# A change to a kernel

A Trainium2 kernel in Tile for eight cores. Each change is traced through the code before it is run; then its result is given, and at the end why.

## The inputs

From the reference program:

~~~python
D_MODEL = 1024
BATCH = 1
SEQ = 1024
DEPTH = 1
N_MEM = 256
D_FF = 2816
D_POOL = 512
POOL_WINDOWS = (2, 4, 8, 16)
N_POOL_GROUPS = len(POOL_WINDOWS)
POOL_GROUP = D_POOL // N_POOL_GROUPS
D_SSM = 256
SSM_GROUP = 16
N_SSM_GROUPS = D_SSM // SSM_GROUP
SSM_STATE = 64
N_XHEADS = 4
XHEAD_DIM = D_MODEL // N_XHEADS
D_IN = D_POOL + D_SSM + 2 * D_MODEL
EPS = 1e-6
kernel_name = "hybrid_pool_s5_gated_encoder_layer"
~~~

The reference program's inputs, by name, type and shape, before any split over the cores:

~~~text
x: bfloat16 [1, 1024, 1024]
mem: bfloat16 [1, 256, 1024]
ffn1_norm: bfloat16 [1, 1024]
ffn1_w_gate: bfloat16 [1, 1024, 2816]
ffn1_w_up: bfloat16 [1, 1024, 2816]
ffn1_w_down: bfloat16 [1, 2816, 1024]
mix_norm: bfloat16 [1, 1024]
w_in: bfloat16 [1, 1024, 2816]
pool_w: bfloat16 [1, 4, 128, 128]
pool_scale: bfloat16 [1, 512]
w_pool_proj: bfloat16 [1, 512, 1024]
ssm_a_re: bfloat16 [1, 2, 16, 64]
ssm_a_im: bfloat16 [1, 2, 16, 64]
ssm_log_dt: bfloat16 [1, 2, 16]
ssm_b_re: bfloat16 [1, 2, 16, 64, 16]
ssm_b_im: bfloat16 [1, 2, 16, 64, 16]
ssm_c_re: bfloat16 [1, 2, 16, 16, 64]
ssm_c_im: bfloat16 [1, 2, 16, 16, 64]
ssm_d: bfloat16 [1, 256]
w_glu_val: bfloat16 [1, 256, 1024]
w_glu_gate: bfloat16 [1, 256, 1024]
w_mix_out: bfloat16 [1, 1024, 1024]
xattn_norm: bfloat16 [1, 1024]
mem_norm: bfloat16 [1, 1024]
w_q: bfloat16 [1, 1024, 1024]
w_kv: bfloat16 [1, 1024, 2048]
w_xo: bfloat16 [1, 1024, 1024]
ffn2_norm: bfloat16 [1, 1024]
ffn2_w_gate: bfloat16 [1, 1024, 2816]
ffn2_w_up: bfloat16 [1, 1024, 2816]
ffn2_w_down: bfloat16 [1, 2816, 1024]
final_norm: bfloat16 [1024]
~~~

## The kernel

This version passes the check below. Parts that the changes do not touch are left out, as marked.

~~~python
import contextlib
import math
import concourse.bass as bass
from concourse import mybir
from concourse.libnrt import ArmIdentity, get_dma_mask_from_physical
from concourse.replica_groups import get_hbm_peer
F32 = mybir.dt.float32
BF16 = mybir.dt.bfloat16
F16 = mybir.dt.float16
AF = mybir.ActivationFunctionType
ALU = mybir.AluOpType
AX = mybir.AxisListType
ALL = [list(range(8))]
C8 = ("core_a", "core_b", "hbm")
P = 128
D = 1024
FF = 1408
FFB = [(0, 512), (512, 512), (1024, 384)]
EPS = 1e-6
WINDOWS = (2, 4, 8, 16)
T = 8
NCH = 128
MAGIC = 12582912.0
SYNC = mybir.DependencyInfo(mybir.DependencyClass.Sync, mybir.DependencyReason.DATA)
# ... lines 25 to 42 left out
def kernel(tc, ins, outs):
    nc = tc.nc
    out = outs[0]
    V, S, G, PE, SY = nc.vector, nc.scalar, nc.gpsimd, nc.tensor, nc.sync
    with tc.sbuf_pool(name="wts", bufs=1) as wp, tc.sbuf_pool(name="cst", bufs=1) as cp, \
# ... lines 48 to 51 left out
        def load(dst, src, depth=2):
            d = SY.dma_start(out=dst, in_=src)
            if len(bulk) >= depth:
                tc.add_manual_dep(d.ins, bulk[-depth].ins.name, SYNC, reason="shallow DMA queue")
            bulk.append(d)
        x_par = op_.tile([P, D], BF16, tag="s1", name="x_par")
        x_own = op_.tile([P, D], BF16, tag="x1", name="x_own")
        spid = SY.partition_id()
        def load_x(t, r):
            SY.dma_start(out=t[:], in_=ins["x"][0, bass.ds(r, P), :].rearrange("(c j) d -> j c d", j=8))
        rows = cp.tile([8, P], BF16, name="rows")
        rowsa = cp.tile([8, P], BF16, name="rowsa")
        rows2 = cp.tile([36, P], BF16, name="rows2")
        load_x(x_par, ((spid + 1) % 2) * P)
        load_x(x_own, (spid % 2) * P)
        def wtile(tag, k, n):
            return wp.tile([P, k, n], BF16, tag=tag, name=f"w_{tag}")
        def wsrc(src):
            return src.rearrange("(k p) n -> p k n", p=P)
        def load_w(tag, src, k, n, depth=2):
            t = wtile(tag, k, n)
            load(t[:], wsrc(src), depth)
            return t
        def load_ffn(pre, tags, ctags, depth, mid=None):
            g, u, d = [], [], []
            for i, (o, n) in enumerate(FFB):
                for l, nm, tag in ((g, "_w_gate", tags[2 * i]), (u, "_w_up", tags[2 * i + 1])):
# ... lines 79 to 90 left out
                    else:
                        l.append(load_w(tag, src, 8, n, depth))
            for i, (k0, kn) in enumerate([(0, 4), (4, 4), (8, 3)]):
                d.append(load_w(ctags[i], ins[pre + "_w_down"][0, k0 * P:(k0 + kn) * P, :], kn, D))
            return g, u, d
        w1 = load_ffn("ffn1", ["A0", "A1", "A2", "A3", "A4", "A5"], ["C0", "C1", "C2"], 4, True)
        for h in range(2):
            S.dma_start(out=rowsa[0:4, h * 64:(h + 1) * 64], in_=ins["ssm_a_re"][0].rearrange("d g p -> (d g) p"))
            S.dma_start(out=rowsa[4:8, h * 64:(h + 1) * 64], in_=ins["ssm_a_im"][0].rearrange("d g p -> (d g) p"))
        pidt = cp.tile([P, 8], F32, name="pidt")
        pidf = cp.tile([P, 1], F32, name="pidf")
        base = cp.tile([P, 1], F32, name="base")
        tcol = kp.tile([P, P], F32, tag="dg", name="tcol")
        tloc = op_.tile([P, P], F32, tag="cg", name="tloc")
        hio = cp.tile([P, 1], mybir.dt.int32, name="hio")
        hi8 = cp.tile([P, 1], mybir.dt.int32, name="hi8")
        hp = cp.tile([P, 1], F32, name="hp")
        h8 = cp.tile([P, 1], F32, name="h8")
        pj, pc = (cp.tile([P, 1], mybir.dt.int32, name=n) for n in ("pj", "pc"))
        pjf, pcf = (cp.tile([P, 1], F32, name=n) for n in ("pjf", "pcf"))
        dloc = kp.tile([P, P], F32, tag="dg", name="dloc")
        htok = cp.tile([P, 1], F32, name="htok")
        dhal = op_.tile([P, P], F32, tag="sgm", name="dhal")
        own = cp.tile([P, 1], F32, name="own")
        own2 = cp.tile([P, 1], F32, name="own2")
        band = cp.tile([P, 4, P], F16, name="band")
        bandh = cp.tile([P, 4, P], F16, name="bandh")
        ptok = cp.tile([P, 1], F32, name="ptok")
        icnt = cp.tile([P, 4], F32, name="icnt")
        ilo = cp.tile([P, 4], F32, name="ilo")
# ... lines 121 to 124 left out
        idf = cp.tile([P, P], F32, name="idf")
        V.memset(idf[:], 0.0)
        onesb = op_.tile([P, 256], BF16, tag="gst", name="onesb")
        V.memset(onesb[:], 1.0)
        nhalf = cp.tile([P, 1], F32, name="nhalf")
        V.memset(nhalf[:], -0.5)
        eps = cp.tile([P, 1], F32, name="eps")
        V.memset(eps[:], EPS)
        onesf = cp.tile([P, P], F32, name="onesf")
# ... lines 134 to 136 left out
        ld = cp.tile([P, 4], BF16, name="ld")
        G.dma_start(out=ld[:], in_=ins["ssm_log_dt"][0].rearrange("d g -> (d g)").partition_broadcast(P))
        idb = cp.tile([P, P], BF16, name="idb")
        V.tensor_copy(out=idb[:], in_=idf[:])
        idh = cp.tile([P, P], F16, name="idh")
        V.tensor_copy(out=idh[:], in_=idf[:])
        b1 = cp.tile([P, 4, 16], BF16, name="b1")
        b2 = cp.tile([P, 4, 16], BF16, name="b2")
        crow = cp.tile([P, P], BF16, name="crow")
        dsk = cp.tile([16, 2], BF16, name="dsk")
        memt = op_.tile([P, 2, D], BF16, tag="m4", name="memt")
# ... lines 148 to 154 left out
        def small_loads():
            for i, n in enumerate(["mix_norm", "xattn_norm", "ffn2_norm", "mem_norm"]):
                G.dma_start(out=rows2[i * 8:(i + 1) * 8, :], in_=ins[n][0, :].rearrange("(k p) -> k p", p=P))
            G.dma_start(out=rows2[32:36, :], in_=ins["pool_scale"][0, :].rearrange("(k p) -> k p", p=P))
            G.dma_start(out=memt[:], in_=ins["mem"][0].rearrange("(m p) d -> p m d", p=P))
            G.dma_start(out=dsk[:], in_=ins["ssm_d"][0, :].rearrange("(g h) -> h g", h=16))
        def tps(dt=BF16):
            return pt.tile([P, 1024], dt, tag="tp", name="tp")
        class two:
            def __init__(self, name):
                self.t = [pp.tile([P, 512], F32, tag="gu", name=name) for _ in range(2)]
            def __getitem__(self, i):
                return self.t[i[1]][(i[0], *i[2:])]
        def bc(ap, n):
            return ap.unsqueeze(2).broadcast_to([ap.shape[0], ap.shape[1], n])
        def mean_square(srcs, name):
            junk = op_.tile([P, D], BF16, tag="junk", name="junk")
            ss = cp.tile([P, 4], F32, name=name + "_ss")
            pre = eps
            for i, src in enumerate(srcs):
                S.activation(out=junk[:, 0:src.shape[1]], in_=src, func=AF.Square, scale=D ** -0.5,
                             accum_out=ss[:, i:i + 1])
                if i + 1 < len(srcs):
                    pre2 = cp.tile([P, 1], F32, name=f"{name}_pre{i}")
# ... lines 179 to 181 left out
            ms = cp.tile([P, 1], F32, name=name + "_ms")
            V.tensor_tensor(out=ms[:], in0=ss[:, n:n + 1], in1=pre[:], op=ALU.add)
            return ms
        def rstd(srcs, name):
            ms = mean_square(srcs, name)
            r = cp.tile([P, 1], F32, name=name + "_r")
            G.tensor_tensor(out=r[:], in0=ms[:], in1=nhalf[:], op=ALU.pow)
            return r
        def transpose_gain(src, gain, dst, acts=False):
            ps = tps(src.dtype)
            ident = idh if src.dtype == F16 else idb
            for k in range(8):
                PE.transpose(ps[:, k * P:(k + 1) * P], src[:, k * P:(k + 1) * P], ident[:])
            for h in range(2):
                pv = ps[:].rearrange("p (k t) -> p k t", k=8)[:, 4 * h:4 * h + 4, :]
                o = dst[:, 4 * h:4 * h + 4, :]
                if gain is None:
                    (S.copy if acts and h else V.tensor_copy)(out=o, in_=pv)
                else:
                    V.tensor_tensor(out=o, in0=pv, in1=bc(gain[:, 4 * h:4 * h + 4], P), op=ALU.mult)
        def keep_warm(bank, n):
            for _ in range(n):
                PE.matmul(bank, lhsT=idh[:], rhs=band[:].rearrange("p g t -> p (g t)"), start=True, stop=True)
        def tr_half(src, h, gain, dst, act=False):
            tp = tps(src.dtype)
            ident = idh if src.dtype == F16 else idb
            for k in range(4):
                PE.transpose(tp[:, k * P:(k + 1) * P], src[:, (4 * h + k) * P:(4 * h + k + 1) * P], ident[:])
            pv = tp[:, 0:512].rearrange("p (k t) -> p k t", k=4)
            o = dst[:, 4 * h:4 * h + 4, :]
            if gain is None:
                (S.copy if act else V.tensor_copy)(out=o, in_=pv)
            elif act:
                for k in range(4):
                    S.activation(out=o[:, k, :], in_=pv[:, k, :], func=AF.Copy, scale=gain[:, 4 * h + k:4 * h + k + 1])
            else:
                V.tensor_tensor(out=o, in0=pv, in1=bc(gain[:, 4 * h:4 * h + 4], P), op=ALU.mult)
        def pump(gen, budget):
            while budget > 0:
                cost = next(gen, "stop")
                if cost == "stop":
                    return
                budget -= cost
        class Ffn:
            def __init__(self, w, pump):
                self.w, self.late, self.pump = w, [], pump
            def unit(self, b, hT, r, hidT, mid=None, ps=None):
                o, n = FFB[b]
# ... lines 230 to 235 left out
                if mid:
                    mid()
                if self.pump:
                    self.pump()
                self.up(b, ps, r, self.gate(b, ps, r), hidT)
            def gate(self, b, ps, r):
                n = FFB[b][1]
                sg = kp.tile([P, 512], F32, tag="sg", name="sg")
                S.activation(out=sg[:, 0:n], in_=ps[:, 0, 0:n], func=AF.Silu, scale=r)
                return sg
            def up(self, b, ps, r, sg, hidT):
                o, n = FFB[b]
                hid = kp.tile([P, 512], BF16, tag="hid", name="hid")
                V.scalar_tensor_tensor(out=hid[:, 0:n], in0=ps[:, 1, 0:n], scalar=r, in1=sg[:, 0:n],
                                       op0=ALU.mult, op1=ALU.mult)
                self.late.append((o, n, hid, hidT))
            def flush(self):
                for o, n, hid, hidT in self.late:
                    tp = tps()
                    for i in range(n // P):
                        PE.transpose(tp[:, i * P:(i + 1) * P], hid[:, i * P:(i + 1) * P], idb[:])
                    (S.copy if self.pump else V.tensor_copy)(
                        out=hidT[:, o // P:(o + n) // P, :], in_=tp[:, 0:n].rearrange("p (k t) -> p k t", t=P))
                self.late = []
        def ffn_down(w, hidT, js=(0, 1), ps=None, mid=None, late=None):
            ps = ps or two("dn")
            for j in js:
                for kk in range(11):
                    if late and j == 0 and kk == 8:
                        late()
                    PE.matmul(ps[:, j, :], lhsT=hidT[:, kk, :], rhs=w[2][kk // 4][:, kk % 4, j * 512:(j + 1) * 512],
                              start=(kk == 0), stop=(kk == 10))
                if mid:
                    mid(j, ps)
            return ps
        rcv1 = op_.tile([P, D], BF16, name="rcv1")
        rcv2 = op_.tile([P, D], BF16, name="rcv2")
        pkr = op_.tile([P, 1026], BF16, name="pkr")
        kT = op_.tile([P, 8, 256], F16, name="kT")
        vv = op_.tile([P, 2, 8, P], BF16, name="vv")
        X = op_.tile([P, 2, 8, 16], BF16, name="X")
        halo = op_.tile([P, 512], F16, name="halo")
        yT = op_.tile([P, 2, 8, 16], BF16, name="yT")
        cc = body.enter_context(tc.collective(
            replica_groups=ALL, shared_outs=[t[:] for t in (rcv1, rcv2, pkr, kT, vv, X, halo, yT)], sems=7))
        sem_p1, sem_kv, sem_x, sem_h, sem_y, sem_p2, sem_p3 = cc.sems
        def pair_send(dst, src, sem):
            for arm in tc.SwitchCoreId([mybir.EngineType.Pool], n=128):
                peer = get_hbm_peer(arm.pa)
                cc.remote_dma(dst, src, remote_sem=sem, pid=peer.peer_pid, routing_id=peer.peer_routing_id,
                              dma_engine_mask=peer.peer_dma_mask)
        def pair_wait(dst, sem):
            cc.wait_inc(sem, 16, acquire=[dst])
        chip = [ArmIdentity(k, n=128) for k in range(128)]
        def to_first(cg, parts, before_last):
            done = cg.sems[len(parts)]
            for arm in tc.SwitchCoreId([mybir.EngineType.Pool], n=128):
                peers = chip[int(arm) // 8 * 8:int(arm) // 8 * 8 + 8]
                (first,) = [a for a in peers if a.logical % 8 == 0]
                mask = {a.logical % 8: get_dma_mask_from_physical(int(a), int(first)) for a in peers}
                rank = arm.logical % 8
                if rank:
                    for i, (dst, src, sem) in enumerate(parts):
                        if i + 1 == len(parts):
                            before_last()
                        cg.remote_dma(dst[:, rank], src, remote_sem=sem, pid=first.pa.pnc, local_sem=done,
                                      routing_id=first.pa.rid, dma_engine_mask=mask[rank])
                    cg.wait_inc(done, len(parts) * bin(mask[rank]).count("1"), block_collective=True,
                                acquire_for_writing=[src for _, src, _ in parts])
                else:
                    cg.wait_entry_barrier(synchronizes=[dst for dst, _, _ in parts])
                    before_last()
                    for dst, _, sem in parts:
                        cg.wait_inc(sem, sum(bin(mask[r]).count("1") for r in range(1, 8)), acquire=[dst])
        cols = cp.tile([P, 8], F32, name="cols")
        colsa = cp.tile([P, 8], F32, name="colsa")
        a_re, a_im = colsa[:, 0:4], colsa[:, 4:8]
        def small_rows(dst, src):
            gps = tps()
            PE.transpose(gps[:, 0:8], src[:], idb[0:8, 0:8])
            V.tensor_copy(out=dst[:], in_=gps[:, 0:8])
        warm = pp.tile([P, 512], F32, tag="gu", name="warm")
        for _ in range(22):
            PE.matmul(warm[:, 0:256], lhsT=onesb[:, 0:P], rhs=onesb[:], start=True, stop=True)
        V.tensor_copy(out=pidf[:], in_=pidt[:, bass.ds(V.partition_id(), 1)])
        V.tensor_scalar_mul(out=base[:], in0=pidf[:], scalar1=128.0)
        V.tensor_scalar(out=hi8[:], in0=hio[:], scalar1=7, scalar2=None, op0=ALU.bitwise_and)
        V.tensor_copy(out=hp[:], in_=hio[:])
        V.tensor_copy(out=h8[:], in_=hi8[:])
        V.tensor_scalar(out=pj[:], in0=hio[:], scalar1=4, scalar2=None, op0=ALU.logical_shift_right)
        V.tensor_scalar(out=pc[:], in0=hio[:], scalar1=15, scalar2=None, op0=ALU.bitwise_and)
        V.tensor_copy(out=pjf[:], in_=pj[:])
        V.tensor_copy(out=pcf[:], in_=pc[:])
        V.scalar_tensor_tensor(out=pjf[:], in0=pcf[:], scalar=8.0, in1=pjf[:], op0=ALU.mult, op1=ALU.add)
        V.tensor_scalar_mul(out=htok[:], in0=hp[:], scalar1=16.0)
        V.scalar_tensor_tensor(out=htok[:], in0=h8[:], scalar=-15.0, in1=htok[:], op0=ALU.mult, op1=ALU.add)
        V.tensor_scalar(out=htok[64:128], in0=htok[64:128], scalar1=-904.0, scalar2=None, op0=ALU.add)
        V.tensor_tensor(out=own[:], in0=htok[:], in1=base[:], op=ALU.subtract)
        V.tensor_scalar(out=own2[:], in0=own[:], scalar1=0.0, scalar2=None, op0=ALU.is_ge)
        V.tensor_scalar(out=own[:], in0=own[:], scalar1=128.0, scalar2=None, op0=ALU.is_lt)
        V.tensor_tensor(out=own[:], in0=own[:], in1=own2[:], op=ALU.mult)
        V.tensor_scalar_mul(out=own[:], in0=own[:], scalar1=1.0e6)
        small_rows(cols, rows)
        xs = {"p": x_par, "o": x_own}
        xT = {n: op_.tile([P, 8, P], F16, tag="xT" + n, name="xT" + n) for n in "po"}
        for n in "po":
            transpose_gain(xs[n], cols, xT[n])
        r0 = {n: rstd([xs[n][:]], "r0" + n) for n in "po"}
        small_rows(colsa, rowsa)
        hid1 = {n: op_.tile([P, 11, P], BF16, tag="hidT" + n, name="hidT" + n) for n in "po"}
        st = {}
        def ssm_tables():
            def tmp(shape, tag):
                return kp.tile(shape, F32, tag=tag, name=tag)
            def small(name, shape=(P, 4)):
                return cp.tile(list(shape), F32, name=name)
            iot = cp.tile([P, 129], F32, name="iot")
            G.iota(iot[:], pattern=[[1, 129]], base=0, channel_multiplier=0, allow_small_or_imprecise_dtypes=True)
            yield 0.00
            dt = small("dt")
            S.activation(out=dt[:], in_=ld[:], func=AF.Exp)
            yield 0.00
            zr = small("zr")
            V.tensor_tensor(out=zr[:], in0=dt[:], in1=a_re, op=ALU.mult)
            yield 0.12
            tht = small("tht")
            V.tensor_tensor(out=tht[:], in0=dt[:], in1=a_im, op=ALU.mult)
            yield 0.12
            mg = cp.tile([P, 4, 9], F32, name="mg")
            i9 = iot[:, 0:9].unsqueeze(1).broadcast_to([P, 4, 9])
            V.tensor_tensor(out=mg[:], in0=i9, in1=bc(zr[:], 9), op=ALU.mult)
            yield 0.12
            S.activation(out=mg[:], in_=mg[:], func=AF.Exp)
            yield 0.00
            th = small("th")
            S.activation(out=th[:], in_=zr[:], func=AF.Tanh, scale=0.5)
            yield 0.00
            f1 = small("f1")
            V.tensor_scalar_mul(out=f1[:], in0=tht[:], scalar1=1.0 / (2 * math.pi))
            yield 0.12
            def reduce_turns(x, t):
                V.tensor_scalar(out=t, in0=x, scalar1=MAGIC, scalar2=MAGIC, op0=ALU.add, op1=ALU.subtract)
                V.tensor_tensor(out=x, in0=x, in1=t, op=ALU.subtract)
            rt = small("rt")
            reduce_turns(f1[:], rt[:])
            yield 0.12
            def sincos(ang, sn, cs, t):
                S.activation(out=sn, in_=ang, func=AF.Sin, scale=2 * math.pi)
                V.tensor_scalar(out=ang, in0=ang, scalar1=0.25, scalar2=None, op0=ALU.add)
                reduce_turns(ang, t)
                S.activation(out=cs, in_=ang, func=AF.Sin, scale=2 * math.pi)
            ang = cp.tile([P, 4, 9], F32, name="ang")
            V.tensor_tensor(out=ang[:], in0=i9, in1=bc(f1[:], 9), op=ALU.mult)
            yield 0.12
            at = cp.tile([P, 4, 9], F32, name="at")
            reduce_turns(ang[:], at[:])
            yield 0.12
            f8 = small("f8")
            V.tensor_copy(out=f8[:], in_=ang[:, :, 8])
            yield 0.12
            sn = cp.tile([P, 4, 9], F32, name="sn")
            cs = cp.tile([P, 4, 9], F32, name="cs")
            sincos(ang[:], sn[:], cs[:], at[:])
            yield 0.12
            sh = small("sh")
            S.activation(out=sh[:], in_=f1[:], func=AF.Sin, scale=math.pi)
            yield 0.00
            em1 = small("em1")
            V.scalar_tensor_tensor(out=em1[:], in0=mg[:, :, 1], scalar=1.0, in1=th[:], op0=ALU.add, op1=ALU.mult)
            yield 0.12
            nr = small("nr")
            V.tensor_tensor(out=nr[:], in0=em1[:], in1=cs[:, :, 1], op=ALU.mult)
            yield 0.12
            V.tensor_tensor(out=sh[:], in0=sh[:], in1=sh[:], op=ALU.mult)
            yield 0.12
            V.scalar_tensor_tensor(out=nr[:], in0=sh[:], scalar=-2.0, in1=nr[:], op0=ALU.mult, op1=ALU.add)
            yield 0.12
            Ar = cp.tile([P, 4, 9], F32, name="Ar")
            Ai = cp.tile([P, 4, 9], F32, name="Ai")
            V.tensor_tensor(out=Ar[:], in0=mg[:], in1=cs[:], op=ALU.mult)
            yield 0.12
            V.tensor_tensor(out=Ai[:], in0=mg[:], in1=sn[:], op=ALU.mult)
            yield 0.12
            den, t0, t1 = small("den"), small("t0"), small("t1")
            V.tensor_tensor(out=t0[:], in0=a_re, in1=a_re, op=ALU.mult)
            yield 0.12
            V.tensor_tensor(out=t1[:], in0=a_im, in1=a_im, op=ALU.mult)
            yield 0.12
            V.tensor_tensor(out=den[:], in0=t0[:], in1=t1[:], op=ALU.add)
            yield 0.12
            V.reciprocal(out=den[:], in_=den[:])
            yield 0.12
            qr, qi = small("qr"), small("qi")
            V.tensor_tensor(out=t0[:], in0=nr[:], in1=a_re, op=ALU.mult)
            yield 0.12
            V.tensor_tensor(out=t1[:], in0=Ai[:, :, 1], in1=a_im, op=ALU.mult)
            yield 0.12
            V.tensor_tensor(out=t0[:], in0=t0[:], in1=t1[:], op=ALU.add)
            yield 0.12
            V.tensor_tensor(out=qr[:], in0=t0[:], in1=den[:], op=ALU.mult)
            yield 0.12
            V.tensor_tensor(out=t0[:], in0=Ai[:, :, 1], in1=a_re, op=ALU.mult)
# ... lines 438 to 444 left out
            sg1 = cp.tile([P, 1], F32, name="sg1")
# ... lines 446 to 449 left out
            u2 = cp.tile([P, 4, 16], F32, name="u2")
            V.tensor_scalar(out=u2[:], in0=b2[:], scalar1=sg1[:], scalar2=None, op0=ALU.mult)
            yield 0.12
            v1 = cp.tile([P, 4, 16], F32, name="v1")
            v2 = cp.tile([P, 4, 16], F32, name="v2")
            t64 = cp.tile([P, 4, 16], F32, name="t64")
            t64b = cp.tile([P, 4, 16], F32, name="t64b")
            V.tensor_tensor(out=t64[:], in0=b1[:], in1=bc(qr[:], 16), op=ALU.mult)
            yield 0.12
            V.tensor_tensor(out=t64b[:], in0=u2[:], in1=bc(qi[:], 16), op=ALU.mult)
            yield 0.12
            V.tensor_tensor(out=v1[:], in0=t64[:], in1=t64b[:], op=ALU.add)
            yield 0.12
            V.tensor_tensor(out=t64[:], in0=u2[:], in1=bc(qr[:], 16), op=ALU.mult)
            yield 0.12
            V.tensor_tensor(out=t64b[:], in0=b1[:], in1=bc(qi[:], 16), op=ALU.mult)
            yield 0.12
            V.tensor_tensor(out=v2[:], in0=t64[:], in1=t64b[:], op=ALU.subtract)
            yield 0.12
            v1b = cp.tile([P, 4, 16], BF16, name="v1b")
            V.tensor_copy(out=v1b[:], in_=v1[:])
            yield 0.12
            cps = tps()
            PE.transpose(cps[:, 0:P], crow[:], idb[:])
            yield 0.00
            cT = cp.tile([P, 2, 4, 16], F32, name="cT")
            V.tensor_copy(out=cT[:].rearrange("p a s h -> p (a s h)"), in_=cps[:, 0:P])
            yield 0.35
            k1 = cp.tile([P, 4, 16], F32, name="k1")
            k2 = cp.tile([P, 4, 16], F32, name="k2")
# ... lines 480 to 483 left out
            V.tensor_scalar_mul(out=k2[0:64], in0=cT[0:64, 1], scalar1=-1.0)
            yield 0.12
            V.tensor_scalar_mul(out=k2[64:128], in0=cT[64:128, 0], scalar1=-1.0)
            yield 0.12
            def outer(dst, m, nE, pa, xa, pb, xb, sub, eng):
                n_ = "g" if eng is G else "v"
                a = kp.tile([P, 9, 16], F32, tag="oa" + n_, name="oa")
                b = kp.tile([P, 9, 16], F32, tag="ob" + n_, name="ob")
                bh = lambda z: z.unsqueeze(2).broadcast_to([P, nE, 16])
                be = lambda z: z.unsqueeze(1).broadcast_to([P, nE, 16])
                eng.tensor_tensor(out=a[:, 0:nE, :], in0=bh(pa), in1=be(xa), op=ALU.mult)
                eng.tensor_tensor(out=b[:, 0:nE, :], in0=bh(pb), in1=be(xb), op=ALU.mult)
                eng.tensor_tensor(out=dst, in0=a[:, 0:nE, :], in1=b[:, 0:nE, :], op=ALU.subtract if sub else ALU.add)
            bx = cp.tile([P, 4, P], BF16, name="bx")
            bs = cp.tile([P, 4, P], BF16, name="bs")
            w1x = cp.tile([P, 4, 9, 16], BF16, name="w1x")
            w2x = cp.tile([P, 4, 8, 16], BF16, name="w2x")
            bxT = op_.tile([P, 4, 8, 16], BF16, tag="sgm", name="bxT")
            bsT = op_.tile([P, 4, 8, 16], BF16, tag="cg", name="bsT")
            for s in range(4):
                fwd = s < 2
                eb = (lambda z: z[:, 7::-1]) if fwd else (lambda z: z[:, 0:8])
                ec = (lambda z: z[:, 1:9]) if fwd else (lambda z: z[:, 8:0:-1])
                ar, ai = Ar[:, s, :], Ai[:, s, :]
                outer(bxT[:, s], P, 8, eb(ar), v1[:, s], eb(ai), v2[:, s], False, V)
                yield 0.62
                outer(bsT[:, s], P, 8, eb(ai), v1[:, s], eb(ar), v2[:, s], True, G)
                yield 0.00
                outer(w1x[:, s], P, 9, ar, k1[:, s], ai, k2[:, s], False, V)
                yield 0.62
                outer(w2x[:, s], P, 8, ec(ar), k2[:, s], ec(ai), k1[:, s], True, G)
                yield 0.00
            w1r = cp.tile([P, 2, 8, 16], BF16, name="w1r")
            for g in range(2):
                V.tensor_copy(out=w1r[:, g], in_=w1x[:, 2 + g, 8:0:-1, :])
                yield 0.12
            rang = op_.tile([P, 4, 129], F32, tag="pk", name="rang")
            rtmp = op_.tile([P, 4, 129], F32, tag="gst", name="rtmp")
            rsn = cp.tile([P, 4, 129], F32, name="rsn")
            rcs = cp.tile([P, 4, 129], F32, name="rcs")
            for s in range(4):
                V.tensor_scalar(out=rang[:, s, :], in0=iot[:], scalar1=f8[:, s:s + 1], scalar2=None, op0=ALU.mult)
                yield 0.35
            reduce_turns(rang[:], rtmp[:])
            yield 0.35
            sincos(rang[:], rsn[:], rcs[:], rtmp[:])
            yield 0.35
            sm = cp.tile([P, 4, 129], F32, name="sm")
            G.memset(sm[:], 0.0)
            yield 0.00
            for s in range(4):
                G.tensor_scalar(out=sm[:, s, 1:129], in0=sm[:, s, 1:129], scalar1=mg[:, s, 8:9], scalar2=None, op0=ALU.add)
                yield 0.00
            yield "stop"
            for src, dst in ((bxT, bx), (bsT, bs)):
                tp = tps()
                for s in range(4):
                    PE.transpose(tp[:, s * P:(s + 1) * P], src[:, s].rearrange("p j h -> p (j h)"), idb[:])
                    yield 0.35
                V.tensor_copy(out=dst[:].rearrange("p s m -> p (s m)"), in_=tp[:, 0:512])
                yield 0.35
            kk = cp.tile([16, 2, 15, 16], BF16, name="kk")
            kkf = op_.tile([16, 2, 2, 8, 16], F32, tag="gst", name="kkf")
            for g in range(2):
                kps = two("kps")
                for d in range(2):
                    s = d * 2 + g
                    PE.matmul(kps[0:16, d, 0:P], lhsT=v1b[:, s, :], rhs=w1x[:, s, 0:8, :].rearrange("p j h -> p (j h)"),
                              start=True, stop=True)
                    yield 0.35
                for d in range(2):
                    V.tensor_copy(out=kkf[:, g, d].rearrange("p j h -> p (j h)"), in_=kps[0:16, d, 0:P])
                    yield 0.35
                V.tensor_copy(out=kk[:, g, 8:15, :], in_=kkf[:, g, 0, 1:8, :])
                yield 0.35
                V.tensor_copy(out=kk[:, g, 0:7, :], in_=kkf[:, g, 1, 7:0:-1, :])
                yield 0.35
                z0 = cp.tile([16, 16], F32, name=f"z0{g}")
                V.tensor_tensor(out=z0[:], in0=kkf[:, g, 0, 0, :], in1=kkf[:, g, 1, 0, :], op=ALU.add)
                yield 0.35
                dskf = cp.tile([16, 1], F32, name=f"dskf{g}")
                V.tensor_copy(out=dskf[:], in_=dsk[:, g:g + 1])
                yield 0.12
                V.scalar_tensor_tensor(out=kk[:, g, 7, :], in0=idf[0:16, 0:16], scalar=dskf[:], in1=z0[:],
                                       op0=ALU.mult, op1=ALU.add)
                yield 0.12
            m0 = cp.tile([P, 2, P], BF16, name="m0")
            for i in range(8):
                G.dma_start(out=m0[i * 16:(i + 1) * 16, :, :],
                            in_=kk[:, :, 7 - i:15 - i, :].rearrange("p g j h -> p g (j h)"))
                yield 0.00
            st.update(locals())
        tabs = ssm_tables()
        pump(tabs, 0.8)
        cols2 = cp.tile([P, 36], F32, name="cols2")
        g_mix, g_xat, g_ffn2, g_mem = (cols2[:, 8 * i:8 * i + 8] for i in range(4))
        pscale = cols2[:, 32:36]
        mns = []
        def mem_norm():
            for m in range(2):
                rm = rstd([memt[:, m, :]], f"rm{m}")
                mns.append((rm, op_.tile([P, D], F16, tag=("hb", "hB")[m], name="mn")))
        def mem_scale():
            for m in range(2):
                S.activation(out=mns[m][1][:], in_=memt[:, m, :], func=AF.Copy, scale=mns[m][0][:])
        def small_cols():
            gps2 = tps()
            PE.transpose(gps2[:, 0:36], rows2[:], idb[0:36, 0:36])
            V.tensor_copy(out=cols2[:], in_=gps2[:, 0:36])
        ffn = Ffn(w1, lambda: pump(tabs, 3.3))
        def bands():
            G.tensor_scalar(out=tcol[:], in0=tloc[:], scalar1=base[:], scalar2=None, op0=ALU.add)
            G.tensor_scalar(out=dloc[:], in0=tloc[:], scalar1=pjf[:], scalar2=-0.5, op0=ALU.subtract, op1=ALU.add)
            G.tensor_scalar(out=dhal[:], in0=tcol[:], scalar1=htok[:], scalar2=-0.5, op0=ALU.subtract, op1=ALU.add)
            G.tensor_tensor(out=dhal[:], in0=dhal[:], in1=dhal[:], op=ALU.mult)
            G.tensor_scalar(out=dhal[:], in0=dhal[:], scalar1=own[:], scalar2=None, op0=ALU.add)
            G.tensor_tensor(out=dloc[:], in0=dloc[:], in1=dloc[:], op=ALU.mult)
            for g, w in enumerate(WINDOWS):
                half2 = ((w - 1) / 2) ** 2
                G.tensor_scalar(out=band[:, g, :], in0=dloc[:], scalar1=half2, scalar2=None, op0=ALU.is_le)
                G.tensor_scalar(out=bandh[:, g, :], in0=dhal[:], scalar1=half2, scalar2=None, op0=ALU.is_le)
        small_loads()
        first = {n: two("gu") for n in "po"}
        for i in range(2):
            for k0 in (0, 4):
                for n in "po":
                    for k in range(k0, k0 + 4):
                        PE.matmul(first[n][:, i, :], lhsT=xT[n][:, k, :], rhs=w1[i][0][:, k, :], start=(k == 0), stop=(k == 7))
        bands()
        sg1 = {n: ffn.gate(0, first[n], r0[n][:]) for n in "po"}
        pump(tabs, 2.8)
        for n in "po":
            ffn.up(0, first[n], r0[n][:], sg1[n], hid1[n])
        V.tensor_tensor(out=ptok[:], in0=pjf[:], in1=base[:], op=ALU.add)
        for g, w in enumerate(WINDOWS):
            V.tensor_scalar(out=icnt[:, g:g + 1], in0=ptok[:], scalar1=float(w // 2), scalar2=1024.0, op0=ALU.add, op1=ALU.min)
            V.tensor_scalar(out=ilo[:, g:g + 1], in0=ptok[:], scalar1=float(-(w // 2)), scalar2=0.0, op0=ALU.add, op1=ALU.max)
        V.tensor_tensor(out=icnt[:], in0=icnt[:], in1=ilo[:], op=ALU.subtract)
        V.reciprocal(out=icnt[:], in_=icnt[:])
        ffn.pump = lambda: pump(tabs, 1.6)
        wkv = op_.tile([P, 2, 8, P], BF16, tag="hA", name="wkv")
        wk, wv = wkv[:, 0], wkv[:, 1]
        kvv = wsrc(ins["w_kv"][0])
        win = ins["w_in"][0]
        w_s = load_w("B0", win[:, 512:768], 8, 256)
        load(wk, kvv[:, :, bass.ds(spid * P, P)])
        load(wv, kvv[:, :, bass.ds(spid * P + D, P)])
        w_p = load_w("B1", win[:, 0:512], 8, 512)
        w_g = [load_w("B%d" % (2 + i), win[:, 768 + 512 * i:1280 + 512 * i], 8, 512) for i in range(4)]
        w_pool = wp.tile([P, 4, P], BF16, name="w_pool")
        load(w_pool[:], ins["pool_w"][0].rearrange("g c d -> c g d"))
        w_gl = wp.tile([P, 4, D], BF16, tag="A0", name="w_gl")
        w_gv, w_gg = w_gl[:, 0:2, :], w_gl[:, 2:4, :]
        for t, n in ((w_gg, "w_glu_gate"), (w_gv, "w_glu_val")):
            v = ins[n][0].rearrange("(r g h) n -> g r h n", g=2, h=16)
            for g in range(2):
                load(t[:, g, :], v[g], 3)
        w_pp = wtile("A1", 4, D)
        load(w_pp[:], wsrc(ins["w_pool_proj"][0]))
        memT = op_.tile([P, 8, 2, P], F16, tag="hs", name="memT")
        ffn.unit(1, xT["p"], r0["p"][:], hid1["p"])
        mem_norm()
        ffn.unit(1, xT["o"], r0["o"][:], hid1["o"], small_cols)
        mem_scale()
        ffn.unit(2, xT["p"], r0["p"][:], hid1["p"])
        transpose_gain(mns[0][1], g_mem, memT[:, :, 0, :])
        ffn.unit(2, xT["o"], r0["o"][:], hid1["o"])
        transpose_gain(mns[1][1], g_mem, memT[:, :, 1, :])
        w_sp = op_.tile([P, 2, 8, P], BF16, tag="hB", name="w_sp")
        for g in range(2):
            G.tensor_copy(out=w_sp[:, g].rearrange("p k (s h) -> p k s h", h=16),
                          in_=w_s[:].rearrange("p k (s g h) -> p g k s h", g=2, h=16)[:, g])
        snd = op_.tile([P, D], BF16, tag="s1", name="snd1")
        def evac_send(j, ps):
            S.copy(out=snd[:, j * 512:(j + 1) * 512], in_=ps[:, j, :])
        pump(tabs, 100)
        ffn_down(w1, hid1["p"], mid=evac_send)
        pair_send(rcv1[:], snd[:], sem_p1)
        ffn.flush()
        pump(tabs, 100)
        kps2 = two("kvps")
        for k in range(8):
            PE.matmul(kps2[:, 0, 0:256], lhsT=wk[:, k, :], rhs=memT[:, k].rearrange("p m t -> p (m t)"),
                      start=(k == 0), stop=(k == 7))
        for m in range(2):
            for k in range(8):
                PE.matmul(kps2[:, 1, m * P:(m + 1) * P], lhsT=memT[:, k, m, :], rhs=wv[:, k, :],
                          start=(k == 0), stop=(k == 7))
        kT_my = op_.tile([P, 256], F16, tag="cg", name="kT_my")
        v_my = op_.tile([P, 2, P], BF16, tag="sgm", name="v_my")
        S.copy(out=kT_my[:], in_=kps2[:, 0, 0:256])
        S.copy(out=v_my[:].rearrange("p m c -> p (m c)"), in_=kps2[:, 1, 0:256])
        inc_kv = cc.remote_dma_broadcast_einops(kT[:], kT_my[:], remote_sem=sem_kv, repeat="R p f -> S p R f")
        inc_kv += cc.remote_dma_broadcast_einops(vv[:], v_my[:], remote_sem=sem_kv, repeat="R p m c -> S p m R c")
        pair_wait(rcv1[:], sem_p1)
        for _ in tabs:
            pass
        bx, bs, w1x, w1r, w2x, m0, rcs, rsn, sm = (st[n] for n in "bx bs w1x w1r w2x m0 rcs rsn sm".split())
        h1 = op_.tile([P, D], F32, tag="hA", name="h1")
        hs = op_.tile([P, D], F32, tag="hs", name="hs1")
        h1b = op_.tile([P, D], BF16, tag="hb", name="h1b")
        H = [slice(0, 512), slice(512, 1024)]
        def combine(w, hidT, rcv, res, hs, dst, dstb, gain=None, dT=None):
            for c in H:
                V.scalar_tensor_tensor(out=hs[:, c], in0=rcv[:, c], scalar=0.5, in1=res[:, c], op0=ALU.mult, op1=ALU.add)
            def mid(j, ps):
                V.scalar_tensor_tensor(out=(dst if dstb is None else dstb)[:, H[j]], in0=ps[:, j, :], scalar=0.5, in1=hs[:, H[j]],
                                       op0=ALU.mult, op1=ALU.add)
                if dstb is not None and j == 1:
                    tr_half(dstb, 0, gain, dT)
            ps = ffn_down(w, hidT, mid=mid)
            if dstb is None:
                return
            tr_half(dstb, 1, gain, dT)
            def exact():
                for j in range(2):
                    V.scalar_tensor_tensor(out=dst[:, H[j]], in0=ps[:, j, :], scalar=0.5, in1=hs[:, H[j]], op0=ALU.mult, op1=ALU.add)
            return exact
        h1T = op_.tile([P, 8, P], F16, tag="xTo", name="h1T")
# ... lines 703 to 707 left out
        dg = kp.tile([P, P], F32, tag="dg", name="dg")
        V.tensor_scalar(out=dg[:], in0=idf[:], scalar1=r1[:], scalar2=None, op0=ALU.mult)
        sps = two("sps")
        for k0 in (0, 4):
            for g in range(2):
                for k in range(k0, k0 + 4):
                    PE.matmul(sps[:, g, 0:P], lhsT=w_sp[:, g, k, :], rhs=h1T[:, k, :], start=(k == 0), stop=(k == 7))
        pps = pt.tile([P, 512], F32, tag="tp", name="pps")
        for k in range(4):
            PE.matmul(pps[:], lhsT=h1T[:, k, :], rhs=w_p[:, k, :], start=(k == 0), stop=(k == 7))
        rb_ps = pt.tile([P, 512], F32, tag="tp", name="rb_ps")
        PE.matmul(rb_ps[:, 0:P], lhsT=onesf[:], rhs=dg[:], start=True, stop=True)
        rb = cp.tile([P, P], F32, name="rb")
        V.tensor_copy(out=rb[:], in_=rb_ps[:, 0:P])
        sT = op_.tile([P, 2, 8, 16], BF16, tag="sT", name="sT")
# ... lines 723 to 731 left out
        pb = op_.tile([P, 512], F16, name="pb")
        V.tensor_scalar(out=pb[:], in0=pps[:], scalar1=r1[:], scalar2=None, op0=ALU.mult)
        h1_exact()
        rh = cp.tile([P, 1], F32, name="rh")
        V.tensor_scalar_mul(out=rh[:], in0=r1[:], scalar1=0.5)
# ... lines 737 to 739 left out
        tg = op_.tile([P, 4, 512], F16, tag="m4", name="tg")
        gps = {}
        def gate(i, half):
            if half == 0:
                gps[i] = pp.tile([P, 512], F32, tag="gu", name="gps")
            for k in range(4 * half, 4 * half + 4):
                PE.matmul(gps[i][:], lhsT=h1T[:, k, :], rhs=w_g[i][:, k, :], start=(k == 0), stop=(k == 7))
            if half == 1:
                S.activation(out=tg[:, i, :], in_=gps[i][:], func=AF.Tanh, scale=rh[:])
# ... lines 749 to 758 left out
        pA = op_.tile([P, 4, P], F32, tag="hs", name="pA")
        pB = op_.tile([P, 4, 129], F32, tag="pk", name="pB")
        V.memset(pB[:, :, 0:1], 0.0)
        V.tensor_tensor(out=pA[:], in0=ss_ps[:, 0, :].rearrange("p (s c) -> p s c", s=4), in1=rcs[:, :, 1:129], op=ALU.mult)
        V.tensor_tensor(out=pB[:, :, 1:129], in0=ss_ps[:, 1, :].rearrange("p (s c) -> p s c", s=4), in1=rsn[:, :, 1:129], op=ALU.mult)
        V.tensor_tensor(out=pB[:, :, 1:129], in0=pB[:, :, 1:129], in1=pA[:], op=ALU.add)
        gst = op_.tile([P, 4, 129], F32, tag="gst", name="gst")
        V.tensor_tensor_scan(out=gst[:].rearrange("p s c -> p (s c)"), data0=sm[:].rearrange("p s c -> p (s c)"),
                             data1=pB[:].rearrange("p s c -> p (s c)"), initial=0.0, op0=ALU.mult, op1=ALU.add)
        cg = op_.tile([P, 4, P], BF16, tag="cg", name="cg")
        sgm = op_.tile([P, 4, P], BF16, tag="sgm", name="sgm")
        V.tensor_tensor(out=cg[:], in0=gst[:, :, 0:P], in1=rcs[:, :, 0:P], op=ALU.mult)
        V.tensor_tensor(out=sgm[:], in0=gst[:, :, 0:P], in1=rsn[:, :, 0:P], op=ALU.mult)
# ... lines 772 to 775 left out
        yps = pt.tile([P, 512], F32, tag="tp", name="yps")
# ... lines 777 to 785 left out
        yg = op_.tile([P, 2, 8, 16], BF16, tag="sT", name="yg")
# ... lines 787 to 793 left out
        qps = pt.tile([P, 512], F32, tag="tp", name="qps")
# ... lines 795 to 798 left out
        pmean = op_.tile([P, 512], F16, tag="cg", name="pmean")
# ... lines 800 to 804 left out
        pooled = op_.tile([P, 4, P], F16, tag="x1", name="pooled")
        tpp = tps(F16)
        for g in range(4):
            PE.transpose(tpp[:, g * P:(g + 1) * P], pmean[:, g * P:(g + 1) * P], idh[:])
        V.tensor_copy(out=pooled[:].rearrange("p g t -> p (g t)"), in_=tpp[:, 0:512])
        mps = pt.tile([P, 512], F32, tag="tp", name="mps")
        for g in range(4):
            PE.matmul(mps[:, g * P:(g + 1) * P], lhsT=w_pool[:, g, :], rhs=pooled[:, g, :], start=True, stop=True)
        mixT = op_.tile([P, 4, P], F16, tag="x1", name="mixT")
        phalf = cp.tile([P, 4], F32, name="phalf")
        V.tensor_scalar_mul(out=phalf[:], in0=pscale, scalar1=0.5)
        V.tensor_tensor(out=mixT[:], in0=mps[:].rearrange("p (g t) -> p g t", g=4), in1=bc(phalf[:], P), op=ALU.mult)
        for i in (2, 3):
            V.tensor_scalar(out=tg[:, i, :], in0=tg[:, i, :], scalar1=0.25, scalar2=0.25, op0=ALU.mult, op1=ALU.add)
        m1 = op_.tile([P, D], F16, tag="hs", name="m1")
        mer = op_.tile([P, D], F16, tag="hb", name="mer")
        merT = op_.tile([P, 8, P], F16, tag="xTp", name="merT")
        yl = [yT[:, g].rearrange("p j c -> p (j c)") for g in range(2)]
        zps = [pt.tile([P, 512], F32, tag="tp", name="zps") for _ in range(2)]
        glu = [two("glu") for _ in range(2)]
        tq = []
        for j in range(2):
# ... lines 827 to 831 left out
            tt = kp.tile([P, 512], F16, tag="hid", name="tt")
            S.activation(out=tt[:], in_=glu[j][:, 0, :], func=AF.Tanh, scale=0.5)
            V.scalar_tensor_tensor(out=tt[:], in0=tt[:], scalar=1.0, in1=tg[:, 2 + j, :], op0=ALU.add, op1=ALU.mult)
            vg = kp.tile([P, 512], F16, tag="sg", name="vg")
# ... lines 836 to 838 left out
        h2 = op_.tile([P, D], F32, tag="hB", name="h2")
        h2b = op_.tile([P, D], BF16, tag="s1", name="h2b")
        h2T = op_.tile([P, 8, P], F16, tag="xTo", name="h2T")
        mo = two("mo")
        def mix(h, j):
            for k in range(4 * h, 4 * h + 4):
                PE.matmul(mo[:, j, :], lhsT=merT[:, k, :], rhs=w_mo[j][:, k, :], start=(k == 0), stop=(k == 7))
        keep_warm(mo[:, 1, :], 2)
        tr_half(mer, 0, None, merT, act=True)
        keep_warm(mo[:, 1, :], 2)
        mix(0, 0)
        tr_half(mer, 1, None, merT, act=True)
        mix(0, 1)
        mix(1, 0)
        mix(1, 1)
        for j in range(2):
            V.tensor_tensor(out=h2b[:, H[j]], in0=mo[:, j, :], in1=h1[:, H[j]], op=ALU.add)
            tr_half(h2b, j, g_xat, h2T, act=(j == 0))
        for j in range(2):
            V.tensor_tensor(out=h2[:, H[j]], in0=mo[:, j, :], in1=h1[:, H[j]], op=ALU.add)
        w2 = load_ffn("ffn2", ["B1", "B2", "B3", "B4", "B5", "A0"], ["C0", "C1", "C2"], 2)
        r2 = rstd([h2b[:, c] for c in H], "r2")
        r2s = cp.tile([P, 1], F32, name="r2s")
        V.tensor_scalar_mul(out=r2s[:], in0=r2[:], scalar1=1.0 / 16.0)
        qT = op_.tile([P, 8, P], F16, tag="hs", name="qT")
        qp, sc = two("qp"), two("sc")
        scv = [z[:].rearrange("p (b m) -> p b m", b=2) for z in sc.t]
        mx, nb, sume = (cp.tile([P, 4], F32, name=n) for n in ("mx", "nb", "sume"))
        pr = op_.tile([P, 4, 256], BF16, tag="hb", name="pr")
        prf = pr[:].rearrange("p h m -> p (h m)")
        prT = op_.tile([P, 8, P], BF16, tag="xTp", name="prT")
        oT = op_.tile([P, 8, P], BF16, tag="xTo", name="oT")
        def q_block(m, ks=range(8)):
            for k in ks:
                PE.matmul(qp[:, m // 4, (m % 4) * P:(m % 4 + 1) * P], lhsT=w_q[m // 4][:, k, (m % 4) * P:(m % 4 + 1) * P],
                          rhs=h2T[:, k, :], start=(k == 0), stop=(k == 7))
        def q_evac(a):
            V.tensor_copy(out=qT[:, 4 * a:4 * a + 4, :].rearrange("p k t -> p (k t)"), in_=qp[:, a, :])
        def scores(a):
            q2 = slice(2 * a, 2 * a + 2)
            for h in (2 * a, 2 * a + 1):
                for i in range(2):
                    PE.matmul(sc[:, a, (h % 2) * 256:(h % 2 + 1) * 256], lhsT=qT[:, 2 * h + i, :], rhs=kT[:, 2 * h + i, :],
                              start=(i == 0), stop=(i == 1))
            V.tensor_reduce(out=mx[:, q2], in_=scv[a], axis=AX.X, op=ALU.max)
            V.tensor_scalar(out=nb[:, q2], in0=mx[:, q2], scalar1=r2s[:], scalar2=-1.0, op0=ALU.mult, op1=ALU.mult)
            for h in (2 * a, 2 * a + 1):
                S.activation(out=pr[:, h, :], in_=scv[a][:, h % 2, :], func=AF.Exp, scale=r2s[:], bias=nb[:, h:h + 1],
                             accum_out=sume[:, h:h + 1])
        def norm(a):
            q2 = slice(2 * a, 2 * a + 2)
            V.reciprocal(out=sume[:, q2], in_=sume[:, q2])
            for h in (2 * a, 2 * a + 1):
                V.tensor_scalar(out=pr[:, h, :], in0=pr[:, h, :], scalar1=sume[:, h:h + 1], scalar2=None, op0=ALU.mult)
        def values(a):
            ops = pp.tile([P, 512], F32, tag="gu", name="ops")
            for j in range(4):
                for m in range(2):
                    PE.matmul(ops[:, j * P:(j + 1) * P], lhsT=vv[:, m, 4 * a + j, :], rhs=prT[:, 4 * a + (j // 2) * 2 + m, :],
                              start=(m == 0), stop=(m == 1))
            V.tensor_copy(out=oT[:, 4 * a:4 * a + 4, :].rearrange("p k t -> p (k t)"), in_=ops[:])
        xo = None
        def project(a, j):
            for k in range(4 * a, 4 * a + 4):
                PE.matmul(xo[:, j, :], lhsT=oT[:, k, :], rhs=w_xo[j][:, k, :], start=(k == 0), stop=(k == 7))
# ... lines 904 to 913 left out
        scores(1)
        tr_half(prf, 0, None, prT)
        keep_warm(qp[:, 0, :], 3)
        values(0)
# ... lines 918 to 920 left out
        project(0, 0)
        tr_half(prf, 1, None, prT, act=True)
        project(0, 1)
        values(1)
# ... lines 925 to 927 left out
        h3 = op_.tile([P, D], F32, tag="hA", name="h3")
        h3b = op_.tile([P, D], BF16, tag="s1", name="h3b")
        pk = op_.tile([P, 1026], BF16, tag="pk", name="pk")
        h3T = pk[:, 0:1024].rearrange("p (k t) -> p k t", k=8)
        for j in range(2):
            V.tensor_tensor(out=h3b[:, H[j]], in0=xo[:, j, :], in1=h2[:, H[j]], op=ALU.add)
            tr_half(h3b, j, g_ffn2, h3T, act=(j == 0))
        for j in range(2):
            V.tensor_tensor(out=h3[:, H[j]], in0=xo[:, j, :], in1=h2[:, H[j]], op=ALU.add)
        r3 = rstd([h3b[:, c] for c in H], "r3")
        V.tensor_copy(out=pk[:, 1024:1025], in_=r3[:])
        V.tensor_tensor(out=pk[:, 1025:1026], in0=r3[:], in1=pk[:, 1024:1025], op=ALU.subtract)
        pair_send(pkr[:], pk[:], sem_p2)
        pair_wait(pkr[:], sem_p2)
        hid2 = {n: op_.tile([P, 11, P], BF16, tag="hidT" + n, name="hidT2" + n) for n in "po"}
        fgain = op_.tile([P, D], BF16, tag="xTp", name="fgain")
        S.dma_start(out=fgain[:], in_=ins["final_norm"][:].partition_broadcast(P))
        ffn = Ffn(w2, None)
        ps = two("gu")
        for k0 in (0, 4):
            for i in range(2):
                for k in range(k0, k0 + 4):
                    PE.matmul(ps[:, i, :], lhsT=h3T[:, k, :], rhs=w2[i][0][:, k, :], start=(k == 0), stop=(k == 7))
        for b in range(2):
            ffn.unit(b, h3T, r3[:], hid2["o"], ps=None if b else ps)
        rp3 = cp.tile([P, 1], F32, name="rp3")
        V.tensor_tensor(out=rp3[:], in0=pkr[:, 1024:1025], in1=pkr[:, 1025:1026], op=ALU.add)
        pT = pkr[:, 0:1024].rearrange("p (k t) -> p k t", k=8)
        for b in range(3):
            ffn.unit(b, pT, rp3[:], hid2["p"])
            if b == 0:
                ev = [wp.tile([P, 8, 512], BF16, tag="B%d" % (1 + j), name=f"ev{j}") for j in range(2)]
                rv = cp.tile([P, 8, 1], F32, name="rv")
# ... lines 961 to 965 left out
        snd = op_.tile([P, D], BF16, tag="s1", name="snd2")
# ... lines 967 to 972 left out
        h4 = op_.tile([P, D], F32, tag="hB", name="h4")
        hs = op_.tile([P, D], F32, tag="hs", name="hs2")
        hg = op_.tile([P, D], BF16, tag="hb", name="hg")
# ... lines 976 to 978 left out
        for i, c in enumerate(cuts):
            ps = pp.tile([P, 512], F32, tag="gu", name="dn")[:, 0:c.stop - c.start]
# ... lines 981 to 985 left out
        r4 = cp.tile([P, 1], F32, name="r4")
# ... lines 987 to 989 left out
        rows = [op_.tile([P, D], BF16, tag=("x1", "s1", "xTo", "hs", "hA", "pk", "hB", "junk")[r], name="o") for r in range(8)]
# ... lines 991 to 1002 left out
~~~

## The check

Each version is built for the chip and then run in the instruction-level simulator with its race detector on. The run must end, and the outputs must be finite and agree with the reference within bounds. A version can fail by a data race, a semaphore race, a deadlock, NaN or inf, wrong values, a read of memory that it has not written, or a refusal by the build. The simulator fills memory that was never written with NaN and refuses most reads of bytes that still belong to an earlier tile. Tile gives a tile its slot at its first write; tiles of one tag take their slots in the order in which the code first writes them, while other ready work may be reordered; a deadlock over slots is found when the kernel is built.

## Change 1, to the kernel above

~~~diff
--- before.py
+++ after.py
@@ -338,10 +338,17 @@
         small_rows(cols, rows)
         xs = {"p": x_par, "o": x_own}
         xT = {n: op_.tile([P, 8, P], F16, tag="xT" + n, name="xT" + n) for n in "po"}
+        xps = {}
         for n in "po":
-            transpose_gain(xs[n], cols, xT[n])
+            xps[n] = tps()
+            for k in range(8):
+                PE.transpose(xps[n][:, k * P:(k + 1) * P], xs[n][:, k * P:(k + 1) * P], idb[:])
+        for h in range(2):
+            for n in "po":
+                V.tensor_tensor(out=xT[n][:, 4 * h:4 * h + 4, :],
+                                in0=xps[n][:].rearrange("p (k t) -> p k t", k=8)[:, 4 * h:4 * h + 4, :],
+                                in1=bc(cols[:, 4 * h:4 * h + 4], P), op=ALU.mult)
         r0 = {n: rstd([xs[n][:]], "r0" + n) for n in "po"}
-        small_rows(colsa, rowsa)
         hid1 = {n: op_.tile([P, 11, P], BF16, tag="hidT" + n, name="hidT" + n) for n in "po"}
         st = {}
         def ssm_tables():
@@ -574,7 +581,6 @@
                 yield 0.00
             st.update(locals())
         tabs = ssm_tables()
-        pump(tabs, 0.8)
         cols2 = cp.tile([P, 36], F32, name="cols2")
         g_mix, g_xat, g_ffn2, g_mem = (cols2[:, 8 * i:8 * i + 8] for i in range(4))
         pscale = cols2[:, 32:36]
@@ -606,6 +612,9 @@
         first = {n: two("gu") for n in "po"}
         for i in range(2):
             for k0 in (0, 4):
+                if (i, k0) == (0, 4):
+                    small_rows(colsa, rowsa)
+                    pump(tabs, 0.8)
                 for n in "po":
                     for k in range(k0, k0 + 4):
                         PE.matmul(first[n][:, i, :], lhsT=xT[n][:, k, :], rhs=w1[i][0][:, k, :], start=(k == 0), stop=(k == 7))
~~~

### Trace

1. Hunks, in order.
 - Hunk 1a: the two `transpose_gain(xs[n], cols, xT[n])` calls become inline code. A new dict `xps` holds two live `tps()` tiles (pool `pt`, tag "tp", [128, 1024] bf16). There are 16 transposes and then four V multiplies into halves of `xT["p"]` and `xT["o"]`, read with `cols`.
 - Hunk 1b: `small_rows(colsa, rowsa)` leaves this place (one "tp" tile, `rowsa`, `colsa`).
 - Hunk 2: `pump(tabs, 0.8)` leaves the place after `tabs = ssm_tables()`.
 - Hunk 3: both reappear inside the `first` loops, at `(i, k0) == (0, 4)`, between matmuls into tag "gu" tiles. No semaphore is named anywhere in the diff.

2. Are the inlined operands those of the helper? `transpose_gain` does `ps = tps(src.dtype)` and picks `idh` only for F16. `x_par` and `x_own` are `[P, D], BF16`, so `tps()` with its BF16 default and `idb` are the same choice, and a transpose output keeps the input dtype. With a gain given, the helper runs `V.tensor_tensor(out=o, in0=pv, in1=bc(gain[:, 4 * h:4 * h + 4], P), op=ALU.mult)`. The new line has the same slices: h=0 takes k 0..3 and h=1 takes k 4..7, output [128, 4, 128] F16. One input is in PSUM and one in SBUF, which respects the one-PSUM-tensor limit for VectorE that the Trainium skill gives in "PSUM — Partial Sum Buffer". The output is in SBUF, so the 4-byte PSUM write rule does not apply.

3. Does each half of `xT` get its own source? The values h=0,n=p; h=0,n=o; h=1,n=p; h=1,n=o write `xT[n][:, 0:4]` and `xT[n][:, 4:8]` from `xps[n]`, keyed by the same `n`. All 8 column groups of both tiles are written. The matmuls read `xT[n][:, k, :]` for k 0..7, hence only written bytes. `cols` is written by `small_rows(cols, rows)`, which stays ahead of this block.

4. Tag "tp": can two live tiles starve each other? 1024 bf16 is 2048 bytes, one bank. The `pt` pool line is left out (among lines 48 to 51), so its `bufs` is not printed. Printed code bounds it: `pps` is written, then `rb_ps` is written and copied out, and only afterwards does `pb` read `pps`. `zps` is also a list of two tiles of this tag. With two slots, the first writes run in this order: `cols` gps in slot 0; `xps["p"]` in slot 1; `xps["o"]` in slot 0, once `V.tensor_copy(out=dst[:], in_=gps[:, 0:8])` for `cols` is done; `colsa` gps in slot 1, once the two V reads of `xps["p"]` are done.

5. Does that last wait form a cycle? The V reads of `xps["p"]` need only its eight transposes and `cols`. V also has `xps["o"]` h=0 between them, which needs the eight "o" transposes; those come before the first matmuls on PE. Nothing V needs for these four multiplies stands behind the `colsa` transpose on PE. So PE may pause before that transpose until V finishes p/h=1, and V never waits on PE work placed after it. The following "tp" tile, in `small_cols` or a `flush`, waits only on o/h=1 or the `colsa` copy. With more slots there is less waiting, so the question closes.

6. Bank conflicts: PE writes `xps["o"]` while V reads `xps["p"]`? They are separate tiles, each padded to a bank, so they lie in different banks. V's reads of `xps["p"]` start after the writes they depend on, by Tile's dependencies. Slot reuse is ordered by the release of the old tile.

7. The transpose inside an open accumulation. The trips are: i=0,k0=0 with n=p: k 0..3, `start` at k=0; n=o likewise. Then i=0,k0=4: the `colsa` transpose first, then p and o: k 4..7, `stop` at k=7. Then i=1 with its two k0 values, without an insertion. At the insertion the two groups `first["p"][:, 0]` and `first["o"][:, 0]` are open. The Trainium skill says a 2-byte transpose clears the bits of its bank as `first_mm` does; "PSUM — Partial Sum Buffer" limits that to one 2 KiB bank. Would it hit an open group? The transpose writes a `pt` tile, while `first` comes from `pp.tile([P, 512], F32, tag="gu")`, live and in other banks. The partial sums keep their bits. The output is 8 columns, an even count from the tile's start, so pairs are aligned.

8. Does the guard fire exactly once? The pairs are (0,0), (0,4), (1,0), (1,4): only the second matches, and the `if` is outside the `n` loop. So one `small_rows` and one pump occur.

9. Who writes `colsa` before it is read? `a_re, a_im = colsa[:, 0:4], colsa[:, 4:8]` are views made early; the readers are inside the generator, starting with `zr`. A generator body runs only on `next`. Its first `next` was the removed pump; is any other pump earlier than the new place? `Ffn(w1, lambda: pump(tabs, 3.3))` only stores the lambda; `ffn.gate` does not pump; `pump(tabs, 2.8)` comes after the loops. So `small_rows(colsa, rowsa)` writes first, and `rowsa` is filled by four S DMAs before both places.

10. Did the generator's cut points move? Budget 0.8 takes seven costs of 0.12: zr, tht, mg, f1, rt, ang, at (0.84), stopping after `at`. That is the same as before, and the next resume is still `pump(tabs, 2.8)` after `bands()`. This part writes only untagged `cp` tiles, so the writes of `tloc`/`bsT` in "cg", `dhal`/`bxT` in "sgm" and the rest of the shared tags keep their order.

11. What was overtaken? `small_loads()` now precedes `G.iota` on the GpSimd queue; it writes `rows2`, `memt` and `dsk`, none touched by the seven steps. `ld`, read by `S.activation(out=dt[:], in_=ld[:], func=AF.Exp)`, is loaded much earlier. The `r0` chain reads `xs` and does not depend on `colsa`.

12. Names: `h`, `k`, `n` were already kernel-scope loop variables, and `n` still ends as "o" after this block. `xps` appears nowhere else in the printed code. The left-out parts of `load_ffn`, `mean_square` and `unit` are not altered by the diff.

13. Weighing: no operand, slot order or reader/writer order was found broken. The riskiest new access is the `colsa` transpose between open `first` groups, closed by `pt.tile(..., tag="tp")` against `pp.tile(..., tag="gu")`; next comes the pair of live `xps` tiles, closed by `pps` and `rb_ps` living together. The forecast is that the version should pass.

Verdict before the run: it passes the check (chance of passing: 94 in 100).

### Result

The version passed the check.

## Why change 1 passed

A near version read memory that it had not written, or went out of bounds:

~~~text
concourse.bass_interp.WorkerFailure: Worker process crashed during simulation: 1 (exit code 1), 2 (exit code 1), 3 (exit code 1), 4 (exit code 1), 5 (exit code 1), 6 (exit code 1), 7 (exit code 1), 8 (exit code 1)
Worker 1 raised RuntimeError: Attempt to read data for sbuf tensor colsa_222 (id: 65) accessed memory that's uninitialized
(The other workers' errors are in this exception's `raised`, and on stderr.)
~~~

From that version to this one:

~~~diff
--- before.py
+++ after.py
@@ -339,7 +339,14 @@
         xs = {"p": x_par, "o": x_own}
         xT = {n: op_.tile([P, 8, P], F16, tag="xT" + n, name="xT" + n) for n in "po"}
+        xps = {}
+        for n in "po":
+            xps[n] = tps()
+            for k in range(8):
+                PE.transpose(xps[n][:, k * P:(k + 1) * P], xs[n][:, k * P:(k + 1) * P], idb[:])
         for h in range(2):
             for n in "po":
-                tr_half(xs[n], h, cols, xT[n])
+                V.tensor_tensor(out=xT[n][:, 4 * h:4 * h + 4, :],
+                                in0=xps[n][:].rearrange("p (k t) -> p k t", k=8)[:, 4 * h:4 * h + 4, :],
+                                in1=bc(cols[:, 4 * h:4 * h + 4], P), op=ALU.mult)
         r0 = {n: rstd([xs[n][:]], "r0" + n) for n in "po"}
         hid1 = {n: op_.tile([P, 11, P], BF16, tag="hidT" + n, name="hidT" + n) for n in "po"}
@@ -575,5 +582,4 @@
             st.update(locals())
         tabs = ssm_tables()
-        pump(tabs, 0.8)
         cols2 = cp.tile([P, 36], F32, name="cols2")
         g_mix, g_xat, g_ffn2, g_mem = (cols2[:, 8 * i:8 * i + 8] for i in range(4))
@@ -606,7 +612,8 @@
         first = {n: two("gu") for n in "po"}
         for i in range(2):
-            if i:
-                small_rows(colsa, rowsa)
             for k0 in (0, 4):
+                if (i, k0) == (0, 4):
+                    small_rows(colsa, rowsa)
+                    pump(tabs, 0.8)
                 for n in "po":
                     for k in range(k0, k0 + 4):
~~~

The place most easily broken is the first read of `colsa`. `a_re, a_im = colsa[:, 0:4], colsa[:, 4:8]` are only views; the bytes come from `V.tensor_copy(out=dst[:], in_=gps[:, 0:8])` inside `small_rows(colsa, rowsa)`. The first reader is the generator's `zr` line, `in1=a_re`, which runs at the first `pump`.

In the near version `pump(tabs, 0.8)` stood right after `tabs = ssm_tables()`, while `small_rows(colsa, rowsa)` waited for `if i:` in the `first` loops. So `zr` was emitted before any writer of `colsa`, and Tile had no earlier write to order it after. The message says just this: a read of `colsa_222` "accessed memory that's uninitialized". Likely the reader is `zr`; the message does not name the instruction.

This version drops the early pump and puts both calls under `if (i, k0) == (0, 4):`, `small_rows(colsa, rowsa)` first. The later `pump(tabs, 2.8)` follows the loops. The rule comes from the code and the message: in straight Tile code like this, outside loops and critical sections, a read of a tile that the core itself fills sees only writes that the program traces before it.

The inlined transposes and multiplies keep `xs`, `xps` and `xT` paired by `n`, with `cols` shared by both, and the inserted transpose writes a "tp" tile, so the open `first` groups in "gu" tiles keep their bits.

The trace in hindsight. Step 9 decided it: it asked who writes `colsa` before the first pump and found `small_rows(colsa, rowsa)` ahead of every reader, the very order the near version lacks. Step 7 rightly closed the 2-byte transpose between open groups by its separate bank. Recounted: seven costs of 0.12 give 0.84, so step 10's cut after `at` stands; the guard of step 8 is true once in four trips. 

Step 4 rests partly on a left-out line: the `pt` pool's `bufs` is unprinted, and two slots were inferred from `pps` with `rb_ps`. The pass settles that the build found no slot deadlock, and that `colsa` is written before it is read. It settles nothing on a chip; not run.

To carry over. When a tile's fill is moved later past a generator that reads it through early-made views, find the generator's first `pump` and check that the fill is still traced before it.
